# A change to a kernel

A Trainium2 kernel in raw Bass. Each change is traced through the code before it is run; then its result is given, and at the end why.

## The inputs

From the reference program:

~~~python
D_MODEL = 1024
BATCH = 1
SEQ = 256
DEPTH = 2
LRU_WIDTH = D_MODEL // 2
LRU_HEADS = 8
LRU_HEAD_DIM = LRU_WIDTH // LRU_HEADS
CONV_WIDTH = 4
LRU_C = 8.0
RWKV_WIDTH = D_MODEL // 2
RWKV_HEAD_DIM = 64
RWKV_HEADS = RWKV_WIDTH // RWKV_HEAD_DIM
DECAY_LORA = 64
AAA_LORA = 64
GATE_LORA = 128
RWKV_IN = 3 * RWKV_WIDTH + DECAY_LORA + AAA_LORA + GATE_LORA
EVEN_IN = 2 * LRU_WIDTH + RWKV_IN
GN_EPS = 64e-5
DIFF_HEAD_DIM = 64
DIFF_HEADS = D_MODEL // (2 * DIFF_HEAD_DIM)
DIFF_V_DIM = 2 * DIFF_HEAD_DIM
QKV_DIM = 2 * DIFF_HEADS * 2 * DIFF_HEAD_DIM + DIFF_HEADS * DIFF_V_DIM
ROPE_DIM = DIFF_HEAD_DIM // 4
ROPE_THETA = 500000.0
Q_BLOCK = 128
FFN_DIM = 2816
N_EXPERTS = 8
TOP_K = 2
EXPERT_DIM = 3584
RMS_EPS = 1e-6
F32 = jnp.float32
GRID_W = 64
CTX_LEN = 256
QBLK = 128
ROPE_THETA_2 = 10000.0
EPS = 1e-6
POOL_GROUPS = 4
POOL_CH = 64
POOL_DIM = POOL_GROUPS * POOL_CH
POOL_WINDOWS = (2, 4, 8, 16)
HEAD_DIM = 64
GQA_HEADS = 12
GQA_KV_HEADS = 4
MLA_HEADS = 8
MLA_V = 64
def setup_inputs(seed=0):
    out = dict(first_inputs(seed))
    for name, value in second_inputs(seed + 1).items():
        if name != "x":
            out[name + "_2"] = value
    return out
def setup_inputs(seed=0):
    import zlib
    import numpy as np
    out = dict(_drawn_inputs(seed))
    spreads = {}
    factors = {'e_gate_a_b': 8.0,
     'e_gate_x_b': 8.0,
     'e_k_k': 4.963,
     'e_k_a': 2.825,
     'e_gn_w': 3.714,
     'e_gn_b': 3.824,
     'o_k_norm': 3.162,
     'o_lambda_q1': 2.693,
     'o_subln': 3.998,
     'ctx_2': 3.295,
     'l0_ada_b_2': 4.057,
     'l0_norm_mix_2': 5.975,
     'l0_norm_ffn_2': 2.684,
     'l0_pool_scale_2': 5.824,
     'l0_q_gain_2': 8.0,
     'l0_k_gain_2': 8.0,
     'l1_ada_b_2': 4.533,
     'l1_norm_mix_2': 8.0,
     'l1_norm_ffn_2': 2.964,
     'l1_mla_q_a_gain_2': 8.0,
     'l1_mla_kv_a_gain_2': 8.0,
     'l1_mla_w_uq_2': 4.619,
     'l1_mla_q_gain_2': 8.0,
     'l1_mla_k_gain_2': 8.0,
     'l1_na_q_gain_2': 8.0,
     'l1_na_k_gain_2': 8.0,
     'l1_na_rpb_2': 40.765}
    for name, (base, spread) in spreads.items():
        noise = np.random.default_rng([zlib.crc32(name.encode()), seed]).standard_normal(out[name].shape)
        drawn = base * np.exp(spread * noise) if base else spread * noise
        out[name] = jnp.asarray(drawn.astype(out[name].dtype))
    for name, factor in factors.items():
        out[name] = (out[name] * factor).astype(out[name].dtype)
    return out
~~~

## The kernel

This version passes the check below. Parts that the changes do not touch are left out, as marked.

~~~python
import math
import numpy as np
import concourse.bass as bass
from concourse import mybir
from contextlib import ExitStack
P = 128
D = 1024
KD = D // P
T = 256
NT = T // P
F_FFN = 2816
N_EXP = 8
# ... lines 13 to 48 left out
CAP = P
MAX_VISITS = N_EXP + 3
# ... lines 51 to 69 left out
N_CONST = 0
# ... lines 71 to 77 left out
def program(nc, x_in, ctx_in, pos_in, pack_in, const_in, band_in, bias_in, stream_in, out):
    f32 = mybir.dt.float32
    f32r = mybir.dt.float32r
    i32 = mybir.dt.int32
# ... lines 82 to 84 left out
    AX = mybir.AxisListType
    MUL, ADD, SUB, MAX, MIN = ALU.mult, ALU.add, ALU.subtract, ALU.max, ALU.min
    ctx = ExitStack()
    with ctx:
        def sb(name, cols, dt=f32):
# ... lines 90 to 98 left out
        const = sb("const", N_CONST)
# ... lines 100 to 103 left out
        with nc.sbuf_tensor("arena", [P, ARENA], f32) as arena:
# ... lines 105 to 110 left out
        psum = ctx.enter_context(nc.psum_tensor("psum", [P, 8, 512], f32))
        sems = {}
        def sem(name):
            if name not in sems:
                sems[name] = ctx.enter_context(nc.semaphore(name))
            return sems[name]
# ... lines 117 to 120 left out
        def ar(o, n, spec=None, **kw):
            assert o + n <= ARENA, (o, n, ARENA)
            v = arena[:, o:o + n]
            return v.rearrange(spec, **kw) if spec else v
# ... lines 125 to 134 left out
        def cst(name):
            o, n = CONST[name]
            return const[:, o:o + n]
        ident = cst("ident")
        slot_of = [ring[:, r * SLOT:(r + 1) * SLOT] for r in range(RING)]
        x_tm = x[:, :].rearrange("p (j d) -> p j d", j=NT)
# ... lines 141 to 149 left out
        def step(eng, ins, name):
            ins.then_inc(sem(name), 1)
            counts[name] = counts.get(name, 0) + 1
            eng.wait_ge(sem(name), counts[name])
# ... lines 154 to 160 left out
        def sm(name, n):
            if name not in SM:
                SM[name] = small[:, sm_at[0]:sm_at[0] + n]
                sm_at[0] += n
                assert sm_at[0] <= 768, name
            return SM[name]
# ... lines 167 to 179 left out
        def tokens_root_act(act, n):
            act.wait_ge(sem("x_squares"), squares[0])
            act.activation(inv_rms[:, 0:n], ss[:, 0:n], ACT.Sqrt, scale=1.0 / D, bias=eps_col).then_inc(sem("rms_out"), 1)
# ... lines 183 to 191 left out
        def norm_dve(dve, k, src, gain, shift, off, meanwhile=None, summed=False, xn=xn, rstd_ctx=None, bank=0, rooted=False, shared=False):
# ... lines 193 to 214 left out
            if shared:
                dve.sem_inc(sem("norm_half"), 1)
# ... lines 217 to 234 left out
        def first_low_dve(dve, gain, hi, lo):
# ... lines 236 to 240 left out
            dve.sem_inc(sem("norm_half"), 1)
            dve.sem_inc(sem("norm_hT"), 1)
# ... lines 243 to 264 left out
        def raw_lo_dve(dve, gain, hi, lo):
# ... lines 266 to 271 left out
            dve.sem_inc(sem("norm_half"), 1)
            dve.sem_inc(sem("norm_hT"), 1)
        def raw_squares_act(act):
            act.activation(eps_root, eps_col, ACT.Sqrt)
            for j in range(NT):
                squares[0] += 1
                act.activation(rows_tm[:, j, :], x_tm[:, j, :], ACT.Square, accum_out=ss[:, j:j + 1]).then_inc(sem("x_squares"), 1)
# ... lines 279 to 288 left out
        def idle_pe(pe, n, bank=7, cols=512):
            for _ in range(n):
                pe.matmul(psum[:, bank, 0:cols], ident, cst("mask4")[:, 0:cols], start=True, stop=True)
# ... lines 292 to 314 left out
        def gate_up_pe(pe, f, at, i, rest=None):
# ... lines 316 to 331 left out
        def down_pe(pe, f, at, i, first, last, marks=False):
# ... lines 333 to 366 left out
        def split_act(act, f, at, i, first=0, end=3):
# ... lines 368 to 400 left out
        def split_dve(dve, f, at, i, first=0, end=3):
# ... lines 402 to 446 left out
        def first_ffn_act(act, gain):
            own, nxt = ffn_at("e_ffn", 0, 0), ffn_at("e_ffn", 0, 1)
# ... lines 449 to 496 left out
        def add_tokens(dve, q, dst, scale_row=None, tmp=None, name="rms_in"):
# ... lines 498 to 554 left out
        def out_split_pe(pe, f, spread=None, between={}):
            def part(k, j, hf):
                dst, tk = psum[:, 2 * j + hf, :], slice(j * P, (j + 1) * P)
                cols = slice(hf * 512, hf * 512 + 512)
# ... lines 559 to 564 left out
            for k in range(BY_BANK):
                if k == 0:
                    slot_ready(pe, f["n0"])
                else:
                    pe.wait_ge(sem("piece_lo"), f["piece0"] + OUT_STEPS.index(k) + 1)
# ... lines 570 to 596 left out
        def add_half_dve(dve, dst, j, hf, bank, scale_row, tmp, name):
            cols = slice(hf * 512, hf * 512 + 512)
# ... lines 599 to 603 left out
        def add_tile_dve(dve, dst, j, src, scale_row=None, tmp=None):
# ... lines 605 to 672 left out
        O_PJ, O_PS, O_YT, O_BON, O_GG, O_PR, O_BM, O_KM, O_MISC = 6144, 11864, 15448, 17496, 18520, 19544, 21592, 22616, 23640
# ... lines 674 to 688 left out
        X, XT, Yb, AbT = [ar(o, 1024, "p (h t) -> p h t", h=16) for o in (8192, 10240, O_BM, 25600)]
# ... lines 690 to 727 left out
        def e_steps_dve(dve, i0, i1):
            for i in range(i0, i1):
                src, hi, lo = e_step(i)
                dve.wait_ge(sem("piece_hi"), 2 + i + 1)
                dve.tensor_tensor(lo, src, hi.bitcast(f32), SUB).then_inc(sem("piece_lo"), 1)
# ... lines 733 to 796 left out
            def S(ins, name="dve_step"):
                step(dve, ins, name)
# ... lines 799 to 834 left out
            def S(ins, name="dve_step"):
                step(dve, ins, name)
# ... lines 837 to 864 left out
            def S(ins, name="pool_step"):
                step(pool, ins, name)
# ... lines 867 to 870 left out
            S(pool.tensor_tensor(gelu, gelu, g, MUL), "pool_out")
            pool.wait_ge(sem("lru_act"), 5)
            S(pool.tensor_tensor(y, y, gelu, MUL), "pool_out")
# ... lines 874 to 894 left out
        def lru_gelu_act(act):
            act.wait_ge(sem("pool_out"), 1)
            act.activation(gelu, gelu, ACT.Sigmoid, scale=2.0 * math.sqrt(2.0 / math.pi)).then_inc(sem("lru_act"), 1)
# ... lines 898 to 909 left out
            def S(ins, name="dve_step"):
                step(dve, ins, name)
# ... lines 912 to 954 left out
        def rwkv_in_act(act):
# ... lines 956 to 976 left out
            act.activation(t4, t4, ACT.Exp, scale=-1.0).then_inc(sem("rw_act"), 1)
# ... lines 978 to 1159 left out
        def rwkv_act(act):
            for j in range(NT):
                act.wait_ge(sem("rw_tm"), j + 1)
                act.wait_ge(sem("pool_out"), 1)
# ... lines 1164 to 1183 left out
            def S(ins, name="dve_step"):
                step(dve, ins, name)
# ... lines 1186 to 1213 left out
            def S(ins, name="dve_step"):
                step(dve, ins, name)
# ... lines 1216 to 1241 left out
        def rwkv_out_pe(pe):
# ... lines 1243 to 1260 left out
            pe.wait_ge(sem("pool_out"), 2)
# ... lines 1262 to 1274 left out
            def S(ins, name="dve_step"):
                step(dve, ins, name)
# ... lines 1277 to 1313 left out
        def piece_dve(dve, f, i):
            src, hi, lo = piece(f, i)
            dve.wait_ge(sem("piece_hi"), f["piece0"] + i + 1)
            dve.tensor_tensor(lo, src, hi.bitcast(f32), SUB).then_inc(sem("piece_lo"), 1)
# ... lines 1318 to 1404 left out
            def S(ins, name="dve_step"):
                step(dve, ins, name)
# ... lines 1407 to 1435 left out
        def diff_dve(dve):
            def S(ins, name="dve_step"):
                step(dve, ins, name)
# ... lines 1439 to 1443 left out
            for s in range(N_QKV):
                for i in next_pieces(qkv_split, s):
                    piece_dve(dve, qkv_split, i)
                if s in (2, 3, 5, 6):
# ... lines 1448 to 1455 left out
                    if j:
                        dve.sem_inc(sem("df_rope"), 1)
# ... lines 1458 to 1490 left out
        def diff_act(act):
# ... lines 1492 to 1503 left out
            def exps(n):
# ... lines 1505 to 1508 left out
                for i in range(2):
                    ins = act.activation(dP[:, u, i, 0:w], psum[:, b + i, 0:w], ACT.Exp, bias=d_mx[:, b + i:b + i + 1],
                                         scale=0.125, accum_out=d_rs[:, b + i:b + i + 1])
# ... lines 1512 to 1541 left out
        def diff_pe(pe):
# ... lines 1543 to 1554 left out
            pe.transpose(psum[:, 6, 0:P], subg, ident).then_inc(sem("df_sub"), 1)
# ... lines 1556 to 1606 left out
        topf = sm("topf", 4)
        gts = sm("gts", 4)
        oneh = sm("oneh", 8)
        over, rank = sm("over", 8), sm("rank", 8)
        topi = sb("topi", 16, u32)
        plan_i = ar(9888, 16).bitcast(i32)
        plan_f = sm("plan_f", 16)
        xe = ar(6144, KD * CAP, "p (k s) -> p k s", k=KD)
        pick = parts(7168, NT * CAP, "p (j s) -> p j s", j=NT)
        giveT = parts(7680, NT * CAP, "p (j t) -> p j t", j=NT)
# ... lines 1617 to 1623 stand in the diff
        vsel, vpos, vwgt = [tables[:, P + 2 * NV * i:P + 2 * NV * (i + 1)] for i in range(3)]
        sel, pos, wgt = [t[:, 0:2 * N_EXP].rearrange("p (e j) -> p e j", j=NT) for t in (vsel, vpos, vwgt)]
        firsts = tables[:, 256:272].rearrange("p (j e) -> p j e", j=NT)
        gates, chosen = tables[:, 272:280], tables[:, 280:296]
        ss_rest, root_bias = sm("ss_rest", 1), sm("root_bias", 1)
# ... lines 1629 to 1637 stand in the diff
        e_silu, e_h = [ar(10240 + 2 * CAP * i, 2 * CAP) for i in range(2)]
        eh_hi, eh_lo = [parts(10752 + 2 * CAP * i, 2 * CAP, "p (b t) -> p b t", b=2) for i in range(2)]
        tot = ar(9856, 8)
        which = ar(10144, 24, "p (n e) -> p n e", e=N_EXP)
        which_tmp = ar(10168, 48, "p (n e) -> p n e", e=N_EXP)
# ... lines 1643 to 1661 left out
        def moe_at(v, p):
            return 2 * (p % 2), v * G_EXP + p // 2, v * PAIRS + p
# ... lines 1664 to 1680 left out
        def moe_gate_up_pe(pe, at, first=False):
            r, turn, pair = at
            for k in range(KD):
                if first and k % 4 == 0:
                    pe.wait_ge(sem("moe_xe"), k // 4 + 1)
                if first and k == 0:
                    pe.wait_ge(sem("moe_w_lo"), 1)
                elif k == (2 if first else 0):
# ... lines 1689 to 1692 left out
                dst = psum[:, 6, :].rearrange("p (m n) -> p m n", m=4)
                pe.matmul(dst, xe_hi[:, k, :], hi, start=(k == 0), stop=False)
                pe.matmul(dst, xe_hi[:, k, :], lo, start=False, stop=False)
# ... lines 1696 to 1715 stand in the diff
            for dst, (c, j) in zip(spare, ctx_parts):
                ins = pe.transpose(dst, xn[:, j, c * P:(c + 1) * P], ident)
            ins.then_inc(sem("moe_tr"), 1)
# ... lines 1719 to 1747 left out
            def S(ins, name="dve_step"):
                step(dve, ins, name)
# ... lines 1750 to 1758 left out
        def route_act(act):
# ... lines 1760 to 1762 left out
            act.activation(xn[:, 0, :], x_tm[:, 0, :], ACT.Square, accum_out=ss[:, 0:1]).then_inc(sem("x_squares"), 1)
            act.wait_ge(sem("x_squares"), squares[0])
            act.activation(inv_rms[:, 0:1], ss[:, 0:1], ACT.Sqrt, scale=1.0 / D, bias=eps_col).then_inc(sem("rms_out"), 1)
# ... lines 1766 to 1773 left out
            act.activation(xn[:, 1, 512:D], x_tm[:, 1, 512:D], ACT.Square, accum_out=ss_rest).then_inc(sem("x_squares"), 1)
            route_turned_act(act, 1)
            act.wait_ge(sem("x_squares"), squares[0])
            act.activation(inv_rms[:, 1:2], ss_rest, ACT.Sqrt, scale=1.0 / D, bias=root_bias).then_inc(sem("rms_out"), 1)
# ... lines 1778 to 1787 left out
            def S(ins, name="dve_step"):
                step(dve, ins, name)
# ... lines 1790 to 1798 left out
        def route_dve(dve):
            def S(ins, name="dve_step"):
                step(dve, ins, name)
            def add(j, hf):
                add_half_dve(dve, x_tm, j, hf, 0, None, None, "dve_step")
                if (j, hf) != (0, 0):
                    dve.sem_inc(sem("route_x"), 1)
# ... lines 1806 to 1828 left out
                ins = dve.tensor_scalar(pick[:, j, :], cst("iota"), pos[:, 0, j:j + 1], sel[:, 0, j:j + 1], ALU.is_equal, MUL)
            ins.then_inc(sem("moe_pick"), 1)
            S(dve.tensor_scalar(over, psum[:, 7, 16:24], float(CAP), None, ALU.is_gt))
            S(dve.tensor_tensor_scan(rank, cst("ones")[:, 0:N_EXP], over, 0.0, MUL, ADD))
            for n, base in ((0, N_EXP), (12, N_EXP - 1)):
                S(dve.tensor_scalar(plan_f[:, n:n + 1], rank[:, 7:8], float(base), None, ADD))
                ins = dve.tensor_copy(plan_i[:, n:n + 1], plan_f[:, n:n + 1])
                if n:
                    ins.then_inc(sem("moe_plan"), 1)
                    dve.wait_ge(sem("moe_plan"), 1)
                else:
# ... lines 1840 to 1858 stand in the diff
            idle_pe(pe, 1, 6)
            pe.wait_ge(sem("norm_xn"), 5)
            moe_gather_pe(pe, 0)
            n_more = moe_more(pe)
            moe_gate_up_pe(pe, moe_at(0, 0), True)
# ... lines 1864 to 1869 stand in the diff
                        if p + 1 == PAIRS:
                            pe.wait_ge(sem("moe_xe"), v + 3)
                        moe_gate_up_pe(pe, moe_at(v, p + 1))
                    moe_down_pe(pe, moe_at(v, p), p)
                    if more and p + 1 == INDEX_AT:
                        pe.wait_ge(sem("moe_pick"), v + 2)
# ... lines 1876 to 1882 stand in the diff
                if more:
                    moe_transpose_pe(pe, moe_at(v, PAIRS), 0)
                    moe_gate_up_pe(pe, moe_at(v, PAIRS + 1))
# ... lines 1886 to 1901 stand in the diff
        def moe_xe_act(act, half):
            ks = slice(4 * half, 4 * half + 4)
            act.wait_ge(sem("moe_xe_own"), half + 1)
            act.activation(xe_hi[:, ks, :], xe[:, ks, :], ACT.Copy).then_inc(sem("moe_xe_hi"), 1)
        def moe_split_act(act, at, p, first=0, end=6, free=True):
            r, turn, pair = at
            for q in range(first, end):
# ... lines 1909 to 1921 left out
        def moe_stage_act(act, at, nxt, p, chunks=(), ctx_parts=(), out=None, xe_next=False, between=None):
            if nxt is not None:
                moe_split_act(act, nxt, p + 1, 0, 3)
            act.wait_ge(sem("moe_gu"), 4 * at[2] + 4)
            act.activation(e_silu.rearrange("p (b n) -> p b n", b=2), gate_up[:, :, 0, :], ACT.Silu).then_inc(sem("moe_silu"), 1)
            if xe_next:
                act.activation(xe_hi, xe, ACT.Copy).then_inc(sem("moe_xe_hi"), 1)
# ... lines 1929 to 1935 stand in the diff
            spare = [psum[:, 7, 2 * P:3 * P], psum[:, 7, 3 * P:4 * P]]
            for src, k in zip(spare, chunks):
                act.activation(xe[:, k, :], src, ACT.Copy, scale=vec("o_ln_ffn", k))
            for src, (c, j) in zip(spare, ctx_parts):
                act.activation(hT[:, c, T + j * P:T + j * P + P], src, ACT.Identity,
                               bias=mod[0][:, c, 1:2], scale=ge(0, 0, 1, c))
            act.activation(eh_hi, psum[:, 7, 0:2 * P].rearrange("p (b t) -> p b t", b=2), ACT.Copy)\
# ... lines 1943 to 1952 stand in the diff
            moe_split_act(act, moe_at(0, 0), 0, 1, 3, False)
            act.wait_ge(sem("moe_choice"), 3)
            act.activation(gates[:, 0:2], gts[:, 2:4], ACT.Sigmoid, scale=-1.0)
            act.activation(gates[:, 2:4], gts[:, 2:4], ACT.Sigmoid).then_inc(sem("small_act"), 1)
            act.activation(junk[:, 0:2], cst("freq")[:, 0:2], ACT.Silu)
            n_more = moe_more(act)
            moe_split_act(act, moe_at(0, 0), 0, 3, 4, False)
            for half in range(2):
                moe_xe_act(act, half)
                moe_split_act(act, moe_at(0, 0), 0, 4 + half, 5 + half, False)
            moe_stage_act(act, moe_at(0, 0), moe_at(0, 1), 0)
            def visit(v, more):
                for p in range(1, PAIRS):
                    moe_stage_act(act, moe_at(v, p), moe_at(v, p + 1) if more or p + 1 < PAIRS else None, p,
                                  chunks_at(p) if more else (), () if more else ctx_parts_at(p),
                                  xe_next=more and p + 1 == PAIRS,
                                  between=(lambda: l0_piece_act(act, 0)) if not more and p + 1 == PAIRS else None)
                    if not more and p == CTX_AT + KD:
                        act.activation(l0_x[1][0], hT[:, :, T:2 * T], ACT.Copy).then_inc(sem("l0_x_hi"), 1)
                if more:
# ... lines 1973 to 1979 stand in the diff
        def moe_pool(pool):
            pool.wait_ge(sem("norm_xn"), 5)
            pool.dma_start(x_rows.rearrange("(j p) d -> p j d", p=P), x_tm).then_inc(sem("moe_rows_in"), 16)
            moe_weights_pool(pool)
# ... lines 1984 to 2003 stand in the diff
            if j + 1 == NT:
                ins.then_inc(sem("moe_pick"), 1)
        def moe_xe_rows_dve(dve, half):
            ks = slice(4 * half, 4 * half + 4)
            dve.wait_ge(sem("moe_gather"), half + 1)
            gain = vec("o_ln_ffn", 4 * half, 4).unsqueeze(2).to_broadcast([P, 4, CAP])
            step(dve, dve.tensor_tensor(xe[:, ks, :], psum[:, 4 + half, :].rearrange("p (c s) -> p c s", c=4), gain, MUL),
                 "moe_xe_own")
        def moe_xe_lo_dve(dve, half):
            ks = slice(4 * half, 4 * half + 4)
            dve.wait_ge(sem("moe_xe_hi"), half + 1)
            dve.tensor_tensor(xe_lo[:, ks, :], xe[:, ks, :], xe_hi[:, ks, :].bitcast(f32), SUB).then_inc(sem("moe_xe"), 1)
        def moe_split_lo(eng, at, p, first=0, end=6):
            r, turn, pair = at
            for q in range(first, end):
# ... lines 2019 to 2022 left out
                ins = eng.tensor_tensor(lo, src, hi.bitcast(f32), SUB)
                if q < 2:
# ... lines 2025 to 2031 stand in the diff
            if xe_next is not None:
                dve.wait_ge(sem("moe_xe_hi"), xe_next + 3)
# ... lines 2034 to 2047 stand in the diff
            if nxt is not None:
                moe_split_lo(dve, nxt, p + 1, 5, 6)
        def moe_out_dve(dve, v):
            for hf in range(2):
                dve.wait_ge(sem("moe_out_act"), 2 * v + (hf + 1))
                ins = dve.scalar_tensor_tensor(oute_lo[hf], psum[:, 4 + hf, :].rearrange("p (k t) -> p k t", k=2), gate_s,
                                               oute_hi[:, hf, :].bitcast(f32).rearrange("p (k t) -> p k t", k=2), MUL, SUB)
            ins.then_inc(sem("moe_out_dve"), 1)
        def moe_weights_pool(pool):
            def S(ins, name="pool_step"):
                step(pool, ins, name)
            first, second, gap = [gates[:, 2 * i:2 * i + 2] for i in range(3)]
            pool.wait_ge(sem("small_act"), 2)
            S(pool.tensor_tensor(gap, first, second, SUB))
            for j in range(NT):
                S(pool.tensor_scalar(wgt[:, :, j], firsts[:, j, :], gap[:, j:j + 1], None, MUL))
# ... lines 2064 to 2070 stand in the diff
            iota8 = cst("iota")[:, 0:N_EXP]
            extra = MAX_VISITS - N_EXP
            pool.wait_ge(sem("moe_plan"), 1)
            S(pool.tensor_tensor(rank, rank, over, SUB))
            for n in range(extra):
                S(pool.tensor_scalar(which[:, n, :], rank, float(n), None, ALU.is_equal))
# ... lines 2077 to 2082 left out
            pool.tensor_copy(plan_i[:, 1:12], plan_f[:, 1:12]).then_inc(sem("moe_plan"), 1)
            pool.wait_ge(sem("moe_plan"), 2)
        def moe_more_values_pool(pool):
            def S(ins, name="pool_step"):
                step(pool, ins, name)
            extra = MAX_VISITS - N_EXP
            for dst, src in ((vsel, sel), (vpos, pos), (vwgt, wgt)):
                for n in range(extra):
                    own = which_tmp[:, 0:NT, :]
                    S(pool.tensor_tensor(own, which[:, n, :].unsqueeze(1).to_broadcast([P, NT, N_EXP]),
                                         src.rearrange("p e j -> p j e"), MUL))
# ... lines 2094 to 2101 stand in the diff
            moe_xe_rows_dve(dve, 0)
            moe_xe_rows_dve(dve, 1)
            moe_xe_lo_dve(dve, 0)
            moe_split_lo(dve, own, 0, 3, 4)
            moe_xe_lo_dve(dve, 1)
            moe_split_lo(dve, nxt, 1, 0, 2)
            moe_hidden_dve(dve, own)
            moe_split_lo(dve, nxt, 1, 2, 4)
            dve.wait_ge(sem("moe_h_hi"), 1)
            moe_hidden_lo_dve(dve)
            moe_split_lo(dve, nxt, 1, 4, 6)
        def moe_hidden_dve(dve, at):
            dve.wait_ge(sem("moe_silu"), at[2] + 1)
            dve.tensor_tensor(e_h.rearrange("p (b n) -> p b n", b=2), e_silu.rearrange("p (b n) -> p b n", b=2),
                              gate_up[:, :, 1, :], MUL).then_inc(sem("moe_h32"), 1)
# ... lines 2117 to 2122 stand in the diff
            def visit(v, more, first=False):
                for p in range(1, PAIRS):
# ... lines 2125 to 2143 stand in the diff
                    moe_out_dve(dve, v)
            visit(0, True, True)
            n_more = moe_more(dve)
            with dve.Fori(1, n_more) as v:
                visit(v, True)
# ... lines 2149 to 2156 stand in the diff
            for c in range(8):
                ins = dve.tensor_scalar(d3[:, c, :], ident, mod[layer][:, 8 * idx + c, cond:cond + 1], None, MUL)
            step(dve, ins, "spread_diag")
        def spread_out_dve(dve, q, dst, bank=6):
            dve.wait_ge(sem("spread_ps"), q + 1)
            step(dve, dve.tensor_copy(dst, psum[:, bank:bank + 2, :].rearrange("p b n -> p (b n)")), "spread_ev")
        def spread_dve(dve, q, layer, idx, cond, dst, diag, bank=6):
# ... lines 2164 to 2213 left out
        def attn_act(act, units, probs, pT, scale, between={}):
# ... lines 2215 to 2248 left out
        def attn_dve(dve, units, probs, scale, ready=None, between={}):
            u0 = at_n["dve"]
            at_n["dve"] += len(units)
            def S(ins, name="dve_step"):
                step(dve, ins, name)
# ... lines 2254 to 2311 left out
        def l0_piece_dve(dve, i):
            src, hi, lo = l0_piece(i)
            dve.wait_ge(sem("piece_hi"), L0_PIECE0 + i + 1)
            dve.tensor_tensor(lo, src, hi.bitcast(f32), SUB).then_inc(sem("piece_lo"), 1)
# ... lines 2316 to 2356 left out
        def l0_unit_pe(pe, u):
            q, cond = L0_UNITS[u]
            pe.wait_ge(sem("l0_x_lo"), 1 if cond else 3)
            if q >= 2:
                pe.wait_ge(sem("l0_ev"), L0_UNITS.index((q - 2, cond)) + 1)
# ... lines 2362 to 2393 left out
        def l0_pe(pe):
# ... lines 2395 to 2424 left out
            def part(k, j, hf):
                dst, cols = psum[:, 2 * j + hf, :], slice(hf * 512, hf * 512 + 512)
# ... lines 2427 to 2484 left out
        def g_split_dve(dve, k0, k1):
            for k in range(k0, k1):
                dve.wait_ge(sem("piece_hi"), G_PIECE0 + k - G_PLAIN + 1)
                dve.tensor_tensor(g_weights(r_slot, k), g_weights(slot_of, k), g_hi(k).bitcast(f32), SUB)
                dve.tensor_tensor(g_mix(k).rearrange("p (m n) -> p m n", m=2), mixT[k].rearrange("p (m n) -> p m n", m=2),
                                  g_xh(k).bitcast(f32), SUB).then_inc(sem("piece_lo"), 1)
        def l0_act(act):
            act.activation(eps_root, eps_col, ACT.Sqrt)
            squares[0] += NT
            for j in range(NT):
                act.wait_ge(sem("moe_x"), j + 1)
# ... lines 2496 to 2526 left out
            def pooled_out():
                act.wait_ge(sem("pool_y"), 1)
                for c in range(2):
                    ins = act.activation(mixT[c][:, 0:T], psum[:, 6, c * T:c * T + T], ACT.Copy,
                                         scale=vec("l0_pool_scale_2", c))
# ... lines 2532 to 2534 left out
        def l0_heads_dve(dve, q):
            def S(ins, name="dve_step"):
                step(dve, ins, name)
# ... lines 2538 to 2552 left out
            dve.sem_inc(sem("l0_heads"), 1)
        def l0_dve(dve):
            def S(ins, name="dve_step"):
                step(dve, ins, name)
# ... lines 2557 to 2601 left out
            dve.sem_inc(sem("x_sum"), 1)
# ... lines 2603 to 2634 left out
        def last_ffn_act(act):
# ... lines 2636 to 2640 left out
            def values(j, cs):
                for c in cs:
                    ins = act.activation(last_hv[:, c, TOKENS[j]], last_ps(j, c), ACT.Identity, bias=last_shift(c),
                                         scale=last_gain(c))
# ... lines 2645 to 2649 left out
            act.activation(xn[:, 0, :], x_tm[:, 0, :], ACT.Square, accum_out=ss[:, 0:1]).then_inc(sem("x_squares"), 1)
            act.wait_ge(sem("x_squares"), squares[0])
            act.activation(inv_rms[:, 0:1], ss[:, 0:1], ACT.Sqrt, scale=1.0 / D, bias=eps_col).then_inc(sem("rms_out"), 1)
# ... lines 2653 to 2659 left out
            act.activation(xn[:, 1, 512:D], x_tm[:, 1, 512:D], ACT.Square, accum_out=ss_rest).then_inc(sem("x_squares"), 1)
            act.wait_ge(sem("x_squares"), squares[0])
            act.activation(inv_rms[:, 1:2], ss_rest, ACT.Sqrt, scale=1.0 / D, bias=root_bias).then_inc(sem("rms_out"), 1)
# ... lines 2663 to 2805 left out
        def pair_dve(dve):
            for i in range(N_PAIR):
                half = i // NB_FFN
                hidden_dve(dve, swiglu, pair_at(i), i)
                if i == NB_FFN:
# ... lines 2811 to 2813 left out
                    dve.sem_inc(sem("pair_sum"), 1)
# ... lines 2815 to 2823 left out
                if i == CTX_TURN + KD:
                    dve.wait_ge(sem("px_hi"), 5)
                    dve.tensor_tensor(x_lo, ctx_fm, x_hi.bitcast(f32), SUB).then_inc(sem("px_lo"), 1)
# ... lines 2827 to 2888 left out
        def l1_piece_dve(dve, i):
            src, hi, lo = l1_piece(i)
            dve.wait_ge(sem("piece_hi"), L1_PIECE0 + i + 1)
            dve.tensor_tensor(lo, src, hi.bitcast(f32), SUB).then_inc(sem("piece_lo"), 1)
# ... lines 2893 to 2920 left out
            def S(ins):
                ins.then_inc(sem("route_x"), 1)
                done[0] += 1
                pool.wait_ge(sem("route_x"), done[0])
# ... lines 2925 to 2948 left out
        def l1_kv_pe(pe, t):
# ... lines 2950 to 2957 left out
            if t == 3:
                pe.sem_inc(w_used[n % RING], 1)
# ... lines 2960 to 2966 left out
        def l1_q_pe(pe, j, bank):
# ... lines 2968 to 2974 left out
            if j:
                pe.sem_inc(w_used[n % RING], 1)
# ... lines 2977 to 3062 left out
        def l1_act(act):
# ... lines 3064 to 3113 left out
            act.activation(mqT[0:96], psum[0:96, 0:4, :].rearrange("p b (h t) -> p (b h) t", h=2), ACT.Copy,
                           scale=96.0 ** -0.5).then_inc(sem("l1_act"), 1)
# ... lines 3116 to 3125 left out
            def S(ins, name="dve_step"):
                step(dve, ins, name)
# ... lines 3128 to 3134 left out
        def l1_dve(dve):
            def S(ins, name="dve_step"):
                step(dve, ins, name)
# ... lines 3138 to 3152 left out
            for j in range(NT):
                add_tile_dve(dve, x_tm, j, psum[:, 2 * j:2 * j + 2, :].rearrange("p b n -> p (b n)"), fB, ftmp)
                dve.sem_inc(sem("x_sum"), 1)
# ... lines 3156 to 3168 left out
            dve.sem_inc(sem("l1_dve"), 1)
# ... lines 3170 to 3177 left out
            dve.sem_inc(sem("l1_dve"), 1)
# ... lines 3179 to 3190 left out
            dve.sem_inc(sem("route_x"), 1)
# ... lines 3192 to 3197 left out
            dve.sem_inc(sem("l1_dve"), 1)
            dve.wait_ge(sem("l1_ev"), 8)
            l1_rows_dve(dve, columns(0, C_NK, 8, 64), scratch(8, 64), 64, "l1_na_k_gain_2")
            dve.sem_inc(sem("l1_dve"), 1)
# ... lines 3202 to 3304 left out
        def _(act):
# ... lines 3306 to 3310 left out
            act.activation(lexp, lz, ACT.Exp, scale=-1.0).then_inc(sem("lru_act"), 1)
# ... lines 3312 to 3335 left out
            act.wait_ge(sem("pool_out"), 2)
# ... lines 3337 to 3346 left out
        def _(dve):
            dve.wait_ge(sem("x_in"), 16)
            norm_dve(dve, 0, x_tm, lambda c: vec("e_ln_mix", c), None, 0, lambda: dve.wait_ge(sem("head_in"), 32))
# ... lines 3350 to 3370 left out
            for j in range(NT):
                add_tile_tokens_dve(dve, 0, x_tm, j)
                dve.sem_inc(sem("route_x"), 1)
# ... lines 3374 to 3411 left out
def chunks(v):
    return np.asarray(v).reshape(-1, P).T
def packed(i):
# ... lines 3415 to 3419 left out
    gate = {}
# ... lines 3421 to 3424 left out
        gate[name] = m
# ... lines 3426 to 3440 left out
        at = 0
# ... lines 3442 to 3494 left out
def host_arrays(inputs):
    i = {k: np.asarray(v) for k, v in inputs.items()}
    const, band = constants()
# ... lines 3498 to 3514 left out
~~~

## The check

Each version is built for the chip and then run in the instruction-level simulator with its race detector on. The run must end, and the outputs must be finite and agree with the reference within bounds. A version can fail by a data race, a semaphore race, a deadlock, NaN or inf, wrong values, a read of memory that it has not written, or a refusal by the build. The simulator fills memory that was never written with NaN and refuses most reads of bytes that still belong to an earlier tile.

## Change 1, to the kernel above

~~~diff
--- before.py
+++ after.py
@@ -1617,7 +1617,8 @@
         row_parts = parts(2048, 4096, "p (k t) -> p k t", k=KD)
         oute_hi = parts(7936, D, "p (h n) -> p h n", h=2)
         oute_lo = [row_parts[:, 2 * h:2 * h + 2, 0:T] for h in range(2)]
-        gate_s, gate_t = sm("gate_s", 1), sm("gate_t", NT)
+        oute = ar(7936, D)
+        gate_s, gate_next = sm("gate_s", 1), sm("gate_next", 1)
         NV = MAX_VISITS + 1
         tables = mat("gate_x")
         before = tables[:, 0:P]
@@ -1629,9 +1630,17 @@
         xe_hi, xe_lo = [parts(27648 + D * i, D, "p (k s) -> p k s", k=KD) for i in range(2)]
         AHEAD, POOL_LRU = 4, 3
         INDEX_AT, GATHER_AT = 6, 8
+        BACK_AT, BACK0 = (3, 4, 5, 6, 9, 10, 11, 12), 48
         x_rows = nc.dram_tensor("x_rows", (NT * P, D), f32).ap()
+        y_rows = nc.dram_tensor("y_rows", (MAX_VISITS + 1, P, D), f32).ap()
+        y_flat = y_rows.rearrange("v p d -> (v p) d")
+        back_i = ar(9912, 2 * NT).bitcast(i32)
+        back_f = ar(9916, 2 * NT)
+        back_at, back_ok, back_tmp = [ar(9920 + 2 * NV * i, 2 * NV) for i in range(3)]
+        back_zero = ar(9008, 512)
+        back_x = [ar(6144, D), oute]
         slot_x = ar(0, D)
-        token_of = tables[:, 296:300].rearrange("p (j n) -> p j n", j=NT)
+        token_of = tables[:, 296:302].rearrange("p (j n) -> p j n", j=NT)
         slot_rstd, slot_index = ar(9908, 1), ar(9910, 1).bitcast(i32)
         PAIRS = NB_EXP // 2
         wp_hi, wp_lo = [parts(O_SPLIT + i * 4 * D, 4 * D, "p (q n) -> p q n", q=1) for i in range(2)]
@@ -1696,20 +1705,16 @@
                 ins = pe.matmul(dst, xe_lo[:, k, :], hi, start=False, stop=(k == KD - 1))
                 if k % 2:
                     ins.then_inc(sem("moe_gu"), 1)
-        def moe_transpose_pe(pe, at, p, chunks=(), ctx_parts=(), index=False):
+        def moe_transpose_pe(pe, at, p, chunks=(), ctx_parts=(), more=True):
             pe.wait_ge(sem("moe_h32"), at[2] + 1)
             for h in range(2):
                 ins = pe.transpose(psum[:, 7, h * P:(h + 1) * P], e_h[:, h * P:(h + 1) * P], ident)
             spare = [psum[:, 7, 2 * P:3 * P], psum[:, 7, 3 * P:4 * P]]
-            if p in (1, 2):
+            if p in (1, 2) and not more:
                 ins = pe.transpose(spare[0], pick[:, p - 1, :].bitcast(f32), ident)
-            if p == 1:
+            if p == INDEX_AT and more:
                 for j in range(NT):
-                    ins = pe.matmul(spare[1][:, 0:1], pick[:, j, :].bitcast(f32), gate_t[:, j:j + 1],
-                                    start=(j == 0), stop=(j == NT - 1))
-            if p == INDEX_AT and index:
-                for j in range(NT):
-                    ins = pe.matmul(spare[0][:, 0:2], pick[:, j, :].bitcast(f32), token_of[:, j, :],
+                    ins = pe.matmul(spare[0][:, 0:3], pick[:, j, :].bitcast(f32), token_of[:, j, :],
                                     start=(j == 0), stop=(j == NT - 1))
             for dst, k in zip(spare, chunks):
                 ins = pe.transpose(dst, slot_x[:, k * P:(k + 1) * P], ident)
@@ -1840,19 +1845,14 @@
                     S(ins)
         def moe_pe(pe):
             pe.sem_inc(sem("moe_dn"), AHEAD)
-            def first_sum(j, hf):
-                pe.matmul(psum[:, 2 * j + hf, :], ident, x_tm[:, j, hf * 512:(hf + 1) * 512], start=True, stop=False)
-            for hf in range(2):
-                first_sum(0, hf)
+            idle_pe(pe, 1)
             route_turn_pe(pe, 1)
-            first_sum(1, 0)
             pe.wait_ge(sem("moe_choice"), 1)
             pe.matmul(psum[:, 7, 0:8], before, sel[:, :, 0], start=True, stop=True)
             pe.matmul(psum[:, 7, 8:24].rearrange("p (a e) -> p a e", a=2), cst("ones"),
                       sel[:, :, 0].unsqueeze(1).to_broadcast([P, 2, N_EXP]), start=True, stop=False)
             route_logits_pe(pe, 1)
-            first_sum(1, 1)
-            idle_pe(pe, 1, 5, 256)
+            idle_pe(pe, 1, 5)
             pe.wait_ge(sem("moe_choice"), 2)
             pe.matmul(psum[:, 7, 8:16], before, sel[:, :, 1], start=False, stop=False)
             pe.matmul(psum[:, 7, 16:24], cst("ones"), sel[:, :, 1], start=False, stop=True).then_inc(sem("moe_routed"), 1)
@@ -1864,6 +1864,9 @@
             moe_transpose_pe(pe, moe_at(0, 0), 0)
             moe_gate_up_pe(pe, moe_at(0, 1))
             pe.wait_ge(sem("moe_tables"), 1)
+            for j in range(NT):
+                pe.matmul(psum[:, 0, 0:1], pick[:, j, :].bitcast(f32), token_of[:, j, 2:3],
+                          start=(j == 0), stop=(j == NT - 1))
             def visit(v, more):
                 for p in range(PAIRS):
                     if p > 0 and (p + 1 < PAIRS or more):
@@ -1876,7 +1879,7 @@
                     if more and p + 1 == GATHER_AT:
                         pe.wait_ge(sem("pool_out"), POOL_LRU + v + 1)
                     if not more and p + 1 == CTX_AT:
-                        pe.wait_ge(sem("ctx_xn"), 1)
+                        pe.wait_ge(sem("ctx_xn"), 2)
                     if p + 1 < PAIRS:
                         moe_transpose_pe(pe, moe_at(v, p + 1), p + 1, chunks_at(p + 1) if more else (),
                                          () if more else ctx_parts_at(p + 1), more)
@@ -1886,16 +1889,16 @@
                 else:
                     l0_first_pe(pe)
                 pe.wait_ge(sem("moe_out_act"), 2 * v + 2)
+                if more:
+                    return
                 for j in range(NT):
                     for hf in range(2):
-                        pe.matmul(psum[:, 2 * j + hf, :], giveT[:, j, :], oute_hi[:, hf, :], start=False, stop=False)
-                pe.wait_ge(sem("moe_out_dve"), v + 1)
+                        pe.matmul(psum[:, 2 * j + hf, :], giveT[:, j, :], oute_hi[:, hf, :], start=True, stop=False)
+                pe.wait_ge(sem("moe_out_dve"), 1)
                 for j in range(NT):
                     for hf in range(2):
-                        ins = pe.matmul(psum[:, 2 * j + hf, :], giveT[:, j, :], oute_lo[hf], start=False,
-                                        stop=not more)
-                    if not more:
-                        ins.then_inc(sem("moe_sum"), 1)
+                        ins = pe.matmul(psum[:, 2 * j + hf, :], giveT[:, j, :], oute_lo[hf], start=False, stop=True)
+                    ins.then_inc(sem("moe_sum"), 1)
             with pe.Fori(0, n_more) as v:
                 visit(v, True)
             visit(n_more, False)
@@ -1929,7 +1932,7 @@
             if nxt is not None:
                 moe_split_act(act, nxt, p + 1, 3, 5)
             if out is not None:
-                moe_out_act(act, out)
+                moe_out_act(act, out, True)
             if between:
                 between()
             act.wait_ge(sem("moe_tr"), at[2] + 1)
@@ -1943,10 +1946,11 @@
                .then_inc(sem("moe_h_hi"), 1)
             if nxt is not None:
                 moe_split_act(act, nxt, p + 1, 5, 6)
-        def moe_out_act(act, v):
+        def moe_out_act(act, v, more):
             act.wait_ge(sem("moe_dn"), v * NB_EXP + (NB_EXP + AHEAD))
             for hf in range(2):
-                act.activation(oute_hi[:, hf, :], psum[:, 4 + hf, :], ACT.Copy, scale=gate_s)\
+                dst = oute[:, hf * 512:(hf + 1) * 512] if more else oute_hi[:, hf, :]
+                act.activation(dst, psum[:, 4 + hf, :], ACT.Copy, scale=gate_s)\
                    .then_inc(sem("moe_out_act"), 1)
         def moe_act(act):
             route_act(act)
@@ -1973,7 +1977,7 @@
                     moe_stage_act(act, moe_at(v, PAIRS), moe_at(v, PAIRS + 1), 0, out=v)
                 else:
                     l0_piece_act(act, 1)
-                    moe_out_act(act, v)
+                    moe_out_act(act, v, False)
             with act.Fori(0, n_more) as v:
                 visit(v, True)
             visit(n_more, False)
@@ -1984,20 +1988,60 @@
             moe_split_lo(pool, moe_at(0, 0), 0, 4, 6)
             moe_more_visits_pool(pool)
             moe_more_values_pool(pool)
+            moe_back_pool(pool)
             n_more = moe_more(pool)
-            pool.wait_ge(sem("moe_rows_in"), 16)
+            pool.wait_ge(sem("moe_rows_in"), BACK0)
             with pool.Fori(0, n_more) as v:
                 pool.wait_ge(sem("moe_tables"), v + 2)
                 pool.sem_inc(sem("pool_step"), 1)
                 pool.indirect_dma_start(slot_x, None, x_rows, bass.IndirectOffsetOnAxis(slot_index, 0))\
                     .then_inc(sem("moe_rows_in"), 16)
-                pool.wait_ge(sem("moe_rows_in"), v * 16 + 32)
+                pool.wait_ge(sem("moe_rows_in"), v * 32 + (BACK0 + 16))
                 pool.sem_inc(sem("pool_step"), 1)
                 pool.tensor_scalar(slot_x, slot_x, slot_rstd, None, MUL).then_inc(sem("pool_out"), 1)
+                pool.wait_ge(sem("moe_out_act"), 2 * v + 2)
+                pool.dma_start(y_rows[v + 1], oute).then_inc(sem("moe_rows_in"), 16)
+            pool.wait_ge(sem("moe_rows_in"), n_more * 32 + BACK0)
+            for n in range(2):
+                pool.wait_ge(sem("ctx_xn"), n + 2)
+                if n == 0:
+                    moe_back_index_pool(pool)
+                for j in range(NT):
+                    pool.indirect_dma_start(back_x[j], None, y_flat,
+                                            bass.IndirectOffsetOnAxis(back_i[:, 2 * n + j:2 * n + j + 1], 0))\
+                        .then_inc(sem("moe_rows_in"), 16)
+        def moe_back_pool(pool):
+            def S(ins, name="pool_step"):
+                step(pool, ins, name)
+            S(pool.memset(back_zero[0:1, :], 0.0))
+            for hf in range(2):
+                pool.dma_start(y_rows[0][P - 1:P, hf * 512:(hf + 1) * 512], back_zero[0:1, :]).then_inc(sem("moe_rows_in"), 16)
+            visits = cst("iota")[:, 0:NV].unsqueeze(2).to_broadcast([P, NV, NT])
+            def by_visit(t):
+                return t.rearrange("p (v j) -> p v j", j=NT)
+            S(pool.tensor_scalar(by_visit(back_at), visits, float(P), 1.0, MUL, ADD))
+            S(pool.tensor_tensor(back_at, back_at, vpos, ADD))
+            S(pool.tensor_scalar(back_ok, vpos, 0.0, None, ALU.is_ge))
+            S(pool.tensor_scalar(back_tmp, vpos, float(CAP), None, ALU.is_lt))
+            S(pool.tensor_tensor(back_ok, back_ok, back_tmp, MUL))
+            S(pool.tensor_scalar(by_visit(back_tmp), visits, plan_f[:, 12:13], None, ALU.is_lt))
+            S(pool.tensor_tensor(back_ok, back_ok, back_tmp, MUL))
+            S(pool.tensor_tensor(back_ok, back_ok, vsel, MUL))
+            S(pool.tensor_tensor(back_at, back_at, back_ok, MUL))
+            S(pool.tensor_tensor(back_tmp[:, 0:12], back_at[:, 0:12], back_at[:, 12:24], ADD))
+            S(pool.tensor_tensor(back_tmp[:, 0:6], back_tmp[:, 0:6], back_tmp[:, 6:12], ADD))
+            S(pool.tensor_tensor(back_tmp[:, 0:2], back_tmp[:, 0:2], back_tmp[:, 2:4], ADD))
+            step(pool, pool.tensor_tensor(back_tmp[:, 0:2], back_tmp[:, 0:2], back_tmp[:, 4:6], ADD), "pool_out")
+        def moe_back_index_pool(pool):
+            def S(ins, name="pool_step"):
+                step(pool, ins, name)
+            S(pool.tensor_tensor(back_f[:, 2:4], back_tmp[:, 0:2], back_f[:, 0:2], SUB))
+            S(pool.tensor_scalar(back_f, back_f, float(P - 1), None, ADD))
+            S(pool.tensor_copy(back_i, back_f))
         def visit_col(v, j):
             return bass.ds(v * NT + j, 1) if not isinstance(v, int) else slice(v * NT + j, v * NT + j + 1)
         def moe_gate_dve(dve, v, j):
-            return dve.tensor_scalar(gate_t[:, j:j + 1], cst("ones")[:, 0:1], vwgt[:, visit_col(v, j)], None, MUL)
+            return dve.tensor_scalar(token_of[:, j, 2:3], cst("ones")[:, 0:1], vwgt[:, visit_col(v, j)], None, MUL)
         def moe_pick_dve(dve, v, j):
             at = visit_col(v, j)
             ins = dve.tensor_scalar(pick[:, j, :], cst("iota"), vpos[:, at], vsel[:, at], ALU.is_equal, MUL)
@@ -2025,7 +2069,7 @@
                     ins.then_inc(sem("moe_w_lo"), 1)
                 elif q in (3, 5):
                     ins.then_inc(e_used[r + q // 4], 1)
-        def moe_stage_dve(dve, at, nxt, p, out=None, xe_next=None, index=False):
+        def moe_stage_dve(dve, at, nxt, p, xe_next=None, more=True, gate=None):
             if nxt is not None:
                 moe_split_lo(dve, nxt, p + 1, 0, 3)
             moe_hidden_dve(dve, at)
@@ -2034,14 +2078,13 @@
                 dve.tensor_tensor(xe_lo, xe, xe_hi.bitcast(f32), SUB).then_inc(sem("moe_xe"), 1)
             if nxt is not None:
                 moe_split_lo(dve, nxt, p + 1, 3, 5)
-            if out is not None:
-                moe_out_dve(dve, out)
             dve.wait_ge(sem("moe_h_hi"), at[2] + 1)
-            if p in (1, 2):
+            if p in (1, 2) and not more:
                 dve.tensor_copy(giveT[:, p - 1, :], psum[:, 7, 2 * P:3 * P])
             if p == 1:
-                dve.tensor_copy(gate_s, psum[:, 7, 3 * P:3 * P + 1])
-            if p == INDEX_AT and index:
+                dve.tensor_copy(gate_s, gate)
+            if p == INDEX_AT and more:
+                dve.tensor_copy(gate_next, psum[:, 7, 2 * P + 2:2 * P + 3])
                 dve.tensor_copy(slot_rstd, psum[:, 7, 2 * P + 1:2 * P + 2])
                 dve.tensor_copy(slot_index, psum[:, 7, 2 * P:2 * P + 1]).then_inc(sem("moe_tables"), 1)
             moe_hidden_lo_dve(dve)
@@ -2064,7 +2107,7 @@
                 S(pool.tensor_scalar(chosen[:, 8 * j:8 * j + 8], sel[:, :, j], second[:, j:j + 1], None, MUL))
                 S(pool.tensor_tensor(wgt[:, :, j], wgt[:, :, j], chosen[:, 8 * j:8 * j + 8], ADD))
             S(pool.tensor_copy(token_of[:, :, 1], inv_rms[:, 0:2]))
-            step(pool, pool.tensor_copy(gate_t[:, 0:2], vwgt[:, 0:2]), "moe_tables")
+            step(pool, pool.tensor_copy(token_of[:, :, 2], vwgt[:, 0:2]), "moe_tables")
         def moe_more_visits_pool(pool):
             def S(ins, name="pool_step"):
                 step(pool, ins, name)
@@ -2094,8 +2137,7 @@
                     for e in (4, 2):
                         S(pool.tensor_tensor(own[:, :, 0:e], own[:, :, 0:e], own[:, :, e:2 * e], ADD))
                     S(pool.tensor_tensor(dst[:, 2 * (N_EXP + n):2 * (N_EXP + n) + NT], own[:, :, 0], own[:, :, 1], ADD))
-            step(pool, pool.tensor_scalar(vpos[:, 2 * N_EXP:2 * MAX_VISITS], vpos[:, 2 * N_EXP:2 * MAX_VISITS], -float(CAP),
-                                          None, ADD), "pool_out")
+            S(pool.tensor_scalar(vpos[:, 2 * N_EXP:2 * MAX_VISITS], vpos[:, 2 * N_EXP:2 * MAX_VISITS], -float(CAP), None, ADD))
         def moe_first_dve(dve):
             own, nxt = moe_at(0, 0), moe_at(0, 1)
             moe_split_lo(dve, own, 0, 1, 3)
@@ -2117,6 +2159,14 @@
         def moe_hidden_lo_dve(dve):
             dve.tensor_tensor(eh_lo, psum[:, 7, 0:2 * P].rearrange("p (b t) -> p b t", b=2), eh_hi.bitcast(f32), SUB)\
                .then_inc(sem("moe_h"), 1)
+        def moe_back_dve(dve, v, i):
+            n, j, hf = i // 4, i // 2 % 2, i % 2
+            if i % 4 == 0:
+                dve.wait_ge(sem("moe_rows_in"), v * 32 + (BACK0 + 32 * n + 32))
+            cols = slice(hf * 512, (hf + 1) * 512)
+            ins = dve.tensor_tensor(x_tm[:, j, cols], x_tm[:, j, cols], back_x[j][:, cols], ADD)
+            if i == 3:
+                ins.then_inc(sem("ctx_xn"), 1)
         def moe_dve(dve):
             route_dve(dve)
             moe_first_dve(dve)
@@ -2125,19 +2175,23 @@
                     if not more and p + 1 == PAIRS:
                         l0_lo_dve(dve, 1, slice(0, KD), 1)
                     moe_stage_dve(dve, moe_at(v, p), moe_at(v, p + 1) if more or p + 1 < PAIRS else None, p,
-                                  xe_next=v if more and p + 1 == PAIRS else None, index=more)
+                                  xe_next=v if more and p + 1 == PAIRS else None, more=more,
+                                  gate=psum[:, 0, 0:1] if first else gate_next)
                     if p == 1 and not more:
                         for j in range(NT):
                             ins = dve.tensor_scalar(xn[:, j, :], xc_tm[:, j, :], ctx_rstd[:, j:j + 1], None, MUL)
                         ins.then_inc(sem("ctx_xn"), 1)
                     if more and p in (3, 4):
+                        moe_gate_dve(dve, v + 1, p - 3)
                         moe_pick_dve(dve, v + 1, p - 3)
-                    if more and p in (5, 6):
-                        moe_gate_dve(dve, v + 1, p - 5)
+                    if not more and p in BACK_AT:
+                        moe_back_dve(dve, v, BACK_AT.index(p))
                     if first and p == PAIRS - 1:
                         dve.wait_ge(sem("pool_out"), POOL_LRU)
+                        dve.tensor_reduce(back_f[:, 0:NT], back_at.rearrange("p (v j) -> p j v", j=NT), AX.X, MAX)\
+                           .then_inc(sem("ctx_xn"), 1)
                 if more:
-                    moe_stage_dve(dve, moe_at(v, PAIRS), moe_at(v, PAIRS + 1), 0, out=v)
+                    moe_stage_dve(dve, moe_at(v, PAIRS), moe_at(v, PAIRS + 1), 0)
                 else:
                     l0_piece_dve(dve, 0)
                     l0_piece_dve(dve, 1)
@@ -2149,8 +2203,8 @@
             visit(n_more, False)
             for j in range(NT):
                 dve.wait_ge(sem("moe_sum"), j + 1)
-                step(dve, dve.tensor_copy(x_tm[:, j, :], psum[:, 2 * j:2 * j + 2, :].rearrange("p b n -> p (b n)")),
-                     "moe_x")
+                step(dve, dve.tensor_tensor(x_tm[:, j, :], x_tm[:, j, :],
+                                            psum[:, 2 * j:2 * j + 2, :].rearrange("p b n -> p (b n)"), ADD), "moe_x")
             dve.wait_ge(sem("x_squares"), 4 * NT)
         def spread_diag_dve(dve, layer, idx, cond, diag):
             d3 = diag.rearrange("p (c n) -> p c n", c=8)
~~~

### Trace

**Step 1. Hunks in order.**
- Names: `oute` aliases `oute_hi` (arena 7936 to 8960). `gate_t` gives way to `gate_next`. `y_rows` is a DRAM tensor of 12x128x1024. `back_i`, `back_f`, `back_at`, `back_ok` and `back_tmp` fill 9912 to 9992, `back_zero` 9008 to 9520. `back_x` is `xe`'s bytes (6144 to 7168) plus `oute`. `token_of` gets three columns.
- `moe_transpose_pe`: the `pick` transposes run only in the last visit; the index matmul makes three columns in bank 7.
- `moe_pe`: `first_sum` goes, `idle_pe` comes in; a gate matmul goes into bank 0; `ctx_xn` is awaited at 2; scatter sums only in the last visit.
- ACT: `moe_out_act` writes `oute` when `more`.
- Pool: `moe_back_pool`, a store per visit, then `moe_back_index_pool` and four gathers. Semaphores `moe_rows_in`, `pool_step`, `pool_out`, `ctx_xn`.
- DVE: gate copies move, `moe_back_dve` adds into `x_tm`, a `tensor_reduce` raises `ctx_xn`, and the last sum adds to `x_tm`.

**Step 2. Arena.** `plan_i` ends at 9904; `slot_rstd` is 9908 and `slot_index` 9910. The new small tables end at 9992, below `which` at 10144. `giveT` ends at 7936, where `oute` begins, and `back_zero` starts after 8960. No overlap with the new tables shows among the printed MoE names, the aliases of step 1 apart; lines 1643 to 1661 are left out.

**Step 3. Gate path.** Is `token_of` column 2 written before PE reads it? Pool's `step(pool, pool.tensor_copy(token_of[:, :, 2], vwgt[:, 0:2]), "moe_tables")` precedes PE's `pe.wait_ge(sem("moe_tables"), 1)`. The matmul to bank 0 precedes PE's p=1 transposes, and DVE copies `gate_s` after `moe_h_hi`, so that read is ordered. In visit 0, DVE rewrites column 2 at p=3 and 4, after that. PE reads it for p=6 behind `moe_pick` at v+2, whose increment is on the later `pick` instruction. `gate_next` goes out at p=6 and is used at p=1 of the next visit. ACT's read of `gate_s` for visit v comes before the `moe_h_hi` that DVE awaits in stage PAIRS. Ordered.

**Step 4. `moe_rows_in`.** Rows in 16 plus two zero stores 32 makes 48, which is `BACK0`. Visit 0: gather to 64, wait 64; store to 80. Visit 1: gather to 96, wait 1*32+64 = 96. With n_more = 7 the final wait is 7*32+48 = 272, the full total. DVE waits 272+32, then 272+64, each the total of every DMA issued. The Trainium skill warns that only the full count of DMAs sharing a semaphore proves landing; every wait here is a full count.

**Step 5. `oute` reuse.** Does ACT overwrite `oute` before the store has read it? In iteration v+1 pool awaits both DMAs, then raises `pool_out`, which PE awaits at GATHER_AT before the downs that ACT awaits through `moe_dn`. In the last visit DVE's last read of `back_x[1]` is at p=12, and ACT's `oute_hi` write needs all 28 downs, including p=13, whose `moe_h` DVE raises later. Both are ordered.

**Step 6. `ctx_xn`.** First visit p=13 gives 1; last visit p=1 gives 2; i == 3 (p=6) gives 3. Pool waits 2 and 3, PE waits 2. `xe` as `back_x[0]` is free by then, its split having been made in the previous visit. The second pair of gathers follows DVE's reads of the first pair. No cycle appears: pool's wait on `moe_out_act` 2v+2 is met early in the next visit, before it is needed at p=8.

**Step 7. Index arithmetic.** A served slot gives v*128+1+pos; adding 127 gives (v+1)*128+pos, the row stored as `y_rows[v + 1]`. Unserved gives 127, the zeroed row. The sum less the maximum gives the second of two. n_more is at most 10, so rows reach index 10 of 0..11. Columns 22:24 of `vpos` and `vsel` (visit 11) have no printed writer besides the `mat("gate_x")` contents beneath; if finite, the `is_lt` mask zeroes them. Halving 24, 12, 6, 2 columns is right with j innermost.

**Step 8. PE sums.** Each of banks 0 to 3 gets its own `start=True` group and a stop, and `moe_out_dve` is raised once and awaited at 1. DVE then adds bank pairs to `x_tm`, already summed with the earlier visits. `idle_pe(pe, 1)` overwrites all of bank 7 and the bank 5 filler grows to 512 columns; the readers there lie in omitted lines, so nothing is concluded.

**Step 9. Pool's own steps after the loop.** `moe_back_index_pool` runs three dependent instructions: SUB into `back_f[:, 2:4]`, an in-place ADD over `back_f`, and a copy to `back_i`, which the gathers use as offsets. Each uses `step(pool, ins, "pool_step")`, which waits for `counts[name]`, a number formed while the program is built. Does that still equal the semaphore? In the loop stand `pool.sem_inc(sem("pool_step"), 1)` twice per trip, and these do not pass through `step`, so `counts` does not see them. With n_more at least 7 (rank + N_EXP - 1), the semaphore is at least 14 above `counts`.

Take C for the count before these steps. The semaphore holds C+14 or more. The SUB is issued and the wait asks for C+1: met at once. ADD is issued, wait C+2: met at once. The copy, wait C+3: met at once. Then the gather is issued with `back_i` possibly unwritten.

**Step 10. Does another line order them?** After the loop `pool.wait_ge(sem("moe_rows_in"), n_more * 32 + BACK0)` and `pool.wait_ge(sem("ctx_xn"), n + 2)` precede, and both stand before the SUB. The steps in `moe_back_pool` are not affected, since they come before the loop. The three after it are. The Trainium skill says completion of a Pool instruction gates only what waits on its semaphore and does not hold back the next Pool instruction. A core keeps its own partitions in order, which may save the arithmetic on silicon, but no wait or drain here proves the copy to `back_i` complete before the gather reads it. Since the loop's increments were already ordered on this engine, the wait is simply empty rather than contested: this is a data race on `back_f` and `back_i`, not a semaphore race.

**Step 11. Weighing.** The empty waits occur on every schedule, as n_more is never below 7. They come before anything wrong could reach the output. Behind it rank stale offsets giving wrong rows, then the unseen bank 7 and bank 5 readers. The forecast is a reported race among pool's index instructions and the gather that uses them. The remaining doubt is whether same-queue Pool order satisfies the detector.

Verdict before the run: it fails with a data race (chance of passing: 24 in 100).

### Result

The version failed with a data race.

~~~text
RaceCondition: Single-core race (core 0)
READ(arena) without proper synchronization with prior op WRITE(arena) which is Pool instruction #121, but this READ is only synchronized with Pool instructions through #119.
Prior Instruction I-631 :  PL TensorTensor wait:S[ctx_xn]>=2 out=[dt.float32@arena_set+9918:[[29805, 128], [1, 2]]] in=[dt.float32@arena_set+9968:[[29805, 128], [1, 2]], dt.float32@arena_set+9916:[[29805, 128], [1, 2]]] op=AluOpType.subtract  update:S[pool_step]++1
Current Instruction I-633 :  PL TensorScalarPtr wait:S[pool_step]>=84 out=[dt.float32@arena_set+9916:[[29805, 128], [1, 4]]] in=[dt.float32@arena_set+9916:[[29805, 128], [1, 4]], 127] op0=AluOpType.add reverse0=False op1=AluOpType.bypass reverse1=False apply_transpose=False is_tensor_scalar_addr=False is_scalar_tensor_tensor=False is_tensor_tensor_scan=False negate_second_output=False  update:S[pool_step]++1
~~~

## Trying a fix

Step 9 of the trace found this fault. I-631 is its SUB into `back_f[:, 2:4]` (arena 9918) and I-633 its ADD over 9916; the wait for `pool_step` at 84 is the `counts` value, which omits two increments per trip. The repair adds `n_more * 2` to each such wait.

~~~diff
--- before.py
+++ after.py
@@ -2006,5 +2006,5 @@
                 pool.wait_ge(sem("ctx_xn"), n + 2)
                 if n == 0:
-                    moe_back_index_pool(pool)
+                    moe_back_index_pool(pool, n_more)
                 for j in range(NT):
                     pool.indirect_dma_start(back_x[j], None, y_flat,
@@ -2033,7 +2033,9 @@
             S(pool.tensor_tensor(back_tmp[:, 0:2], back_tmp[:, 0:2], back_tmp[:, 2:4], ADD))
             step(pool, pool.tensor_tensor(back_tmp[:, 0:2], back_tmp[:, 0:2], back_tmp[:, 4:6], ADD), "pool_out")
-        def moe_back_index_pool(pool):
-            def S(ins, name="pool_step"):
-                step(pool, ins, name)
+        def moe_back_index_pool(pool, n_more):
+            def S(ins):
+                ins.then_inc(sem("pool_step"), 1)
+                counts["pool_step"] += 1
+                pool.wait_ge(sem("pool_step"), n_more * 2 + counts["pool_step"])
             S(pool.tensor_tensor(back_f[:, 2:4], back_tmp[:, 0:2], back_f[:, 0:2], SUB))
             S(pool.tensor_scalar(back_f, back_f, float(P - 1), None, ADD))
~~~

Each wait now asks for the full total of `pool_step`, so SUB, ADD, the copy to `back_i` and the gathers follow in turn. A runtime wait of this form already stands as `n_more * 32 + BACK0`, and no semaphore is added. An increment missed by both terms would leave a race, and one counted too many a deadlock. The gathers themselves had not been reached, so a hidden fault is possible. Chance of passing: 72 in 100.

The patched version passed the check.

The pass confirms that waits raised by `n_more * 2` order the SUB, the ADD, the copy to `back_i` and the gathers; the patched version was not run on a chip. The patch cures the fault, since each wait now needs its own producer, and gives up no overlap that the change wanted. The hidden fault that the forecast allowed for did not show. No other Pool step counted on `pool_step` is printed as running after the loop.

## Why change 1 failed

The rule is that a wait orders a read only if its value cannot be reached without the producer. The message applies it even between two Pool instructions; the Trainium skill's GPSIMD page asks for such a wait where a Pool instruction reads partitions that a different core wrote. In the earlier kernel no Pool step counted on `pool_step` is printed as running after the loop, so the loop's uncounted increments emptied no printed wait.

Whether a chip is harmed is open (not run).

The trace in hindsight. Steps 9 and 10 decided it and hold. Step 10's remark that per-core order "may save the arithmetic on silicon" was hedged and remains not run. The doubt in step 11, whether same-queue Pool order satisfies the detector, is settled: it does not. Steps 2 and 8 left points on omitted lines (arena names, readers of banks 5 and 7), and step 7 left columns 22:24 of the tables. The patched version keeps all of these as the change made them and passed the simulator, which settles nothing about a chip. The trace named no separate second fault.

To carry over. When counted steps are added after a runtime loop, check whether the loop raises the same semaphore outside the counter. If it does, the build-time wait value is too low by what the loop added, so the wait can be met before its producer is done.
